# A change to a kernel

A Trainium2 kernel in Tile. Each change is traced through the code before it is run; then its result is given, and at the end why.

## The inputs

From the reference program:

~~~python
D_MODEL = 1024
BATCH = 1
SEQ = 512
DEPTH = 2
CTX_LEN = 256
GRID_W = 64
HEAD_DIM = 64
D_MIX = D_MODEL
NA_HEADS = D_MIX // (4 * HEAD_DIM)
NA_WIDTH = NA_HEADS * HEAD_DIM
CONV_CH = D_MIX // 4
WA_HEADS = D_MIX // (2 * HEAD_DIM)
WA_KV_HEADS = WA_HEADS // 4
WA_QW = WA_HEADS * HEAD_DIM
WA_KVW = WA_KV_HEADS * HEAD_DIM
NA_WIN_ROWS = 8
NA_WIN_COLS = 16
CONV_WIDTH = 3
WA_WINDOW = 128
WA_BLOCK = 128
FFN_DIM = 4 * D_MODEL
ROPE_BASE = 10000.0
EPS = 1e-6
NEG_INF = -1e30
IN_SPLITS = (NA_WIDTH, NA_WIDTH, NA_WIDTH, CONV_CH, CONV_CH, CONV_CH, WA_QW, WA_KVW, WA_KVW)
IN_OFF = tuple(int(v) for v in np.cumsum((0,) + IN_SPLITS))
IN_WIDTH = IN_OFF[-1]
kernel_name = "hymba_natten_shortconv_swa_prefix_dit"
_drawn_inputs = setup_inputs
def setup_inputs(seed: int = 0) -> dict:
    key = jax.random.key(seed)
    ks = jax.random.split(key, 21)
    f32 = jnp.float32
    def nrm(k, shape, s):
        return jax.random.normal(k, shape, f32) * s
    return {
        "x": nrm(ks[0], (BATCH, SEQ, D_MODEL), 1.0),
        "c": nrm(ks[1], (BATCH, D_MODEL), 1.0),
        "ctx": nrm(ks[2], (BATCH, CTX_LEN, D_MODEL), 1.0),
        "c_ctx": nrm(ks[3], (D_MODEL,), 1.0),
        "w_mod": nrm(ks[4], (DEPTH, D_MODEL, 6 * D_MODEL), 0.5 * D_MODEL ** -0.5),
        "b_mod": nrm(ks[5], (DEPTH, 6 * D_MODEL), 0.02),
        "g_norm1": 1.0 + nrm(ks[6], (DEPTH, D_MODEL), 0.02),
        "g_norm2": 1.0 + nrm(ks[7], (DEPTH, D_MODEL), 0.02),
        "w_in": nrm(ks[8], (DEPTH, D_MODEL, IN_WIDTH), D_MODEL ** -0.5),
        "na_q_gain": 1.0 + nrm(ks[9], (DEPTH, HEAD_DIM), 0.02),
        "na_k_gain": 1.0 + nrm(ks[10], (DEPTH, HEAD_DIM), 0.02),
        "na_rpb": nrm(ks[11], (DEPTH, NA_HEADS, 2 * NA_WIN_ROWS - 1, 2 * NA_WIN_COLS - 1), 0.1),
        "conv_w": nrm(ks[12], (DEPTH, CONV_WIDTH, CONV_CH), CONV_WIDTH ** -0.5),
        "conv_bias": nrm(ks[13], (DEPTH, CONV_CH), 0.02),
        "wa_q_gain": 1.0 + nrm(ks[14], (DEPTH, HEAD_DIM), 0.02),
        "wa_k_gain": 1.0 + nrm(ks[15], (DEPTH, HEAD_DIM), 0.02),
        "wa_sink": nrm(ks[16], (DEPTH, WA_HEADS), 0.5),
        "g_out": 1.0 + nrm(ks[17], (DEPTH, D_MIX), 0.02),
        "w_o": nrm(ks[18], (DEPTH, D_MIX, D_MODEL), D_MIX ** -0.5),
        "w_fc1": nrm(ks[19], (DEPTH, D_MODEL, FFN_DIM), D_MODEL ** -0.5),
        "w_fc2": nrm(ks[20], (DEPTH, FFN_DIM, D_MODEL), FFN_DIM ** -0.5),
    }
def setup_inputs(seed=0):
    import zlib
    import numpy as np
    out = dict(_drawn_inputs(seed))
    spreads = {}
    factors = {'g_norm1': 6.416,
     'g_norm2': 4.627,
     'na_q_gain': 8.0,
     'na_k_gain': 8.0,
     'na_rpb': 8.0,
     'conv_bias': 64.0,
     'wa_q_gain': 8.0,
     'wa_k_gain': 8.0,
     'wa_sink': 8.0,
     'g_out': 6.621}
    for name, (base, spread) in spreads.items():
        noise = np.random.default_rng([zlib.crc32(name.encode()), seed]).standard_normal(out[name].shape)
        drawn = base * np.exp(spread * noise) if base else spread * noise
        out[name] = __import__('jax').numpy.asarray(drawn.astype(out[name].dtype))
    for name, factor in factors.items():
        out[name] = (out[name] * factor).astype(out[name].dtype)
    return out
~~~

## The kernel

This version passes the check below. Parts that the changes do not touch are left out, as marked.

~~~python
import heapq
from contextlib import ExitStack
import concourse.bass as bass
import concourse.tile as tile
from concourse import mybir
from concourse._compat import with_exitstack
F32 = mybir.dt.float32
F32R = mybir.dt.float32r
AF = mybir.ActivationFunctionType
ALU = mybir.AluOpType
P = 128
D = 1024
KC = D // P
S = 512
C = 256
T = S + C
DEPTH = 2
HD = 64
EPS = 1e-6
# ... lines 20 to 22 left out
V_G1, V_G2, V_GO, V_CW, V_CB, V_NQ, V_NK, V_WQ, V_WK = 0, 8, 16, 24, 30, 32, 33, 34, 35
NV = 36
M_SH1, M_SC1, M_GT1, M_SH2, M_SC2, M_GT2 = 0, 8, 16, 24, 32, 40
SEGS = ((0, S), (S, T))
SEQ = 'KW, VW, QW(0), QW(1), NK(0), NV(0), NQ(0), QW(2), QW(3), NK(1), NV(1), NQ(1), *CV(0), *CV(1)'
ORDER = (2, 3, 0, 4, 5, 1)
NL, NS = 5, 3
# ... lines 30 to 34 left out
class _Model:
    def __init__(self):
        self.t = 0.0
        self.busy, self.uses, self.base, self.slots = {}, {}, {}, {}
        self.events, self.log = [], []
    @staticmethod
    def box(ap):
        dims = [list(d) for d in ap.ap]
        stride = dims[0][0]
        f0 = ap.offset % stride
        return ap.tensor.name, ap.offset // stride, dims[0][1], f0, f0 + sum((n - 1) * st for st, n in dims[1:]) + 1
    def ready(self, ap, eng, write):
        if ap.space == bass.MemoryType.DRAM:
            return 0.0
        name, p0, pn, f0, f1 = self.box(ap)
        r = self.base.get(name, 0.0)
        for (q0, qn, g0, g1, w, e, t) in self.uses.get(name, ()):
            if (w or write) and q0 < p0 + pn and p0 < q0 + qn and g0 < f1 and f0 < g1:
                if e != eng or w:
                    r = max(r, t + WAIT.get((e, eng), SEM))
        return r
    def note(self, ap, eng, write, t):
        if ap.space == bass.MemoryType.DRAM:
            return
        name, p0, pn, f0, f1 = self.box(ap)
        u = self.uses.setdefault(name, [])
        if write:
            u[:] = [x for x in u if not (p0 <= x[0] and x[0] + x[1] <= p0 + pn and f0 <= x[2] and x[3] <= f1)]
        u.append((p0, pn, f0, f1, write, eng, t))
    def last(self, ap):
        return max([x[6] for x in self.uses.get(ap.tensor.name, ())], default=0.0) + SEM
    def at(self, *aps):
        return max(self.ready(x, "PE", False) for x in aps)
    def place(self, eng, r, c):
        b = self.busy.setdefault(eng, [])
        while b and b[0][1] < self.t - 1000.0:
            b.pop(0)
        i = 0
        for i, (s0, s1) in enumerate(b):
            if s0 - r >= c:
                break
            r = max(r, s1)
        else:
            i = len(b)
# ... lines 79 to 81 left out
    def op(self, eng, c, outs, ins):
        r = max([self.t] + [self.ready(x, eng, False) for x in ins] + [self.ready(x, eng, True) for x in outs])
# ... lines 84 to 99 left out
        for _, _, f in sorted(self.log, key=lambda x: x[:2]):
# ... lines 101 to 107 left out
class _Engine:
# ... lines 109 to 122 left out
    def _cost(self, op, n, outs, ins, k):
# ... lines 124 to 132 left out
        if self._name == "Activation":
            acc = 93.0 if k.get("accum_out") is not None else 0.0
# ... lines 135 to 140 left out
class _Pool:
    def __init__(self, md, real, bufs):
        self._md, self._real, self._bufs = md, real, bufs
    def tile(self, shape, dt, name, tag, bufs=None):
        kw = {} if bufs is None else {"bufs": bufs}
        return self._md.fresh(self._real.tile(shape, dt, name=name, tag=tag, **kw), (id(self), tag), bufs or self._bufs)
class _Flag:
    def __init__(self, md):
        self.md, self.at = md, None
    def set(self, at=None):
        self.at = self.md.t if at is None else at
        heapq.heappush(self.md.events, self.at)
    def __call__(self):
        return self.at is not None and self.at <= self.md.t
class _Res:
    def __init__(self, md, n):
        self.md, self.free, self.later = md, n, []
    def need(self, k=1):
        def ok():
            self.free += sum(x[1] for x in self.later if x[0] <= self.md.t)
            self.later = [x for x in self.later if x[0] > self.md.t]
            return self.free >= k
        return ok
    def take(self, k=1):
        assert self.need(k)()
        self.free -= k
    def give(self, at=None, k=1):
        self.later.append((self.md.t if at is None else at, k))
        heapq.heappush(self.md.events, self.later[-1][0])
class _Order:
    def __init__(self, md):
        self.md, self.streams, self.seq = md, [], 0
    def spawn(self, gen, prio):
        self.seq += 1
        self.streams.append([prio, self.seq, gen, None])
        self.streams.sort(key=lambda x: x[:2])
    def run(self):
        md = self.md
        while self.streams:
# ... lines 180 to 194 left out
            if isinstance(v, float):
                st[3] = _Flag(md)
                st[3].set(v)
            else:
                st[3] = v
@with_exitstack
def hybrid_trunk(ctx: ExitStack, tc: tile.TileContext, a: dict, out: bass.AP):
    nc = tc.nc
    md = _Model()
    vec, act, pool, pe, dma = (_Engine(md, e, n) for e, n in (
        (nc.vector, "DVE"), (nc.scalar, "Activation"), (nc.gpsimd, "Pool"), (nc.tensor, "PE"), (nc.sync, "DMA")))
    cst = ctx.enter_context(tc.tile_pool(name="cst", bufs=1))
    xop = _Pool(md, ctx.enter_context(tc.tile_pool(name="xop", bufs=8)), 8)
# ... lines 208 to 213 stand in the diff
    PS = bass.MemoryType.PSUM
    psp = ctx.enter_context(tc.tile_pool(name="psp", bufs=8, space=PS))
    drp = ctx.enter_context(tc.tile_pool(name="drp", bufs=1, space=bass.MemoryType.DRAM))
    od = _Order(md)
    flag, res = (lambda: _Flag(md)), (lambda n: _Res(md, n))
    r_ps = res(8)
    r_pb, r_pt, r_g, r_l, r_mo, r_tb = res(3), res(2), res(16), res(NL), res(1), res(2)
    nc.scalar.preload_act_table_set("natural_log_exp_and_others")
    def const(name, shape, src=None):
        t = cst.tile(shape, F32, name=name, tag=name)
        if src is not None:
            dma.dma_start(t, src)
        return t
    def tmp(name):
        return tp.tile([P, T], F32, name=name, tag="tmp")
    def long(name):
        r_l.take()
        return lp.tile([P, T], F32, name=name, tag="long")
    def free(t):
        r_l.give(md.last(t))
    cond, ex = tmp("cond")[:, 0:KC * 32].rearrange("p (k n) -> p k n", k=KC), tmp("ex")[:, 0:KC * 32].rearrange("p (k n) -> p k n", k=KC)
    dma.dma_start(cond, a["cond"])
    vecs = const("vecs", [P, DEPTH, NV], a["vecs"])
    xs0 = []
    for k in range(KC):
        t = xop.tile([P, T], F32, name="x0", tag="xo")
        dma.dma_start(t, a["xT"][P * k:P * k + P, :])
        xs0.append(t)
    ident = const("ident", [P, P], a["ident"])
# ... lines 243 to 252 stand in the diff
    vec.reciprocal(ex, ex)
    vec.tensor_tensor(out=sil, in0=cond, in1=ex, op=ALU.mult)
    def late_constants():
        yield f_late
        for t, src in late:
            dma.dma_start(t, src)
        vec.tensor_scalar(out=nsink, in0=sinks, scalar1=-1.0, scalar2=None, op0=ALU.mult)
        for l in range(DEPTH):
            for i, v in enumerate((V_NQ, V_WQ)):
                vec.tensor_scalar(out=gq[:, l, i:i + 1], in0=vecs[:, l, v:v + 1], scalar1=-(HD ** -0.5), scalar2=None,
                                  op0=ALU.mult)
    f_late = flag()
    late = [(const(n, list(a[n].shape)), a[n]) for n in ("sinks", "cosT", "sinT", "wamask", "heads1")]
    sinks, cosT, sinT, wamask, heads1 = [t for t, _ in late]
# ... lines 267 to 323 stand in the diff
        act.activation(hi, raw, AF.Copy)
        pool.tensor_tensor(out=lo, in0=raw, in1=hi.bitcast(F32), op=ALU.subtract)
        return hi, lo
    def steps(ps, w, ah, al, s0, s1, ks, end=KC - 1, first=0):
        hi, lo = w
        for k in ks:
            kc = slice(P * k, P * k + P)
            yield md.at(hi, lo, ah[k][:, s0:s1], al[k][:, s0:s1])
            pe.matmul(ps, lhsT=hi[:, kc], rhs=ah[k][:, s0:s1], start=k == first, stop=False)
            pe.matmul(ps, lhsT=hi[:, kc], rhs=al[k][:, s0:s1], start=False, stop=False)
            pe.matmul(ps, lhsT=lo[:, kc], rhs=ah[k][:, s0:s1], start=False, stop=k == end)
    def bank(s0, s1):
        return psp.tile([P, 512], F32, name="psmm", tag="ps")[:, :s1 - s0]
    class Weights:
        def __init__(self):
            self.srcs, self.raw, self.split = [], [], []
        def add(self, *srcs):
            self.srcs += srcs
        def fetch(self):
            while self.srcs and len(self.raw) < 2:
                raw = wp.tile([P, KC * P], F32, name="wraw", tag="raw")
                dma.dma_start(raw, self.srcs.pop(0))
                self.raw.append(raw)
        def ahead(self):
            self.fetch()
            if self.raw:
                self.split.append(load_w(self.raw.pop(0)))
                self.fetch()
        def next(self):
            if not self.split:
                self.ahead()
            return self.split.pop(0)
    ws = Weights()
    def gemm(w, ah, al, seg, done):
        s0, s1 = seg
        yield r_ps.need()
        r_ps.take()
        ps = bank(s0, s1)
# ... lines 362 to 380 stand in the diff
            act.activation(acc[:, s0:s1], x[:, s0:s1], AF.Square)
        else:
            sq = tmp("sq")
            act.activation(sq[:, s0:s1], x[:, s0:s1], AF.Square)
            vec.tensor_tensor(out=acc[:, s0:s1], in0=acc[:, s0:s1], in1=sq[:, s0:s1], op=ALU.add)
    def split(hi, lo, t, eng):
        act.activation(hi, t, AF.Copy)
        eng.tensor_tensor(out=lo, in0=t, in1=hi.bitcast(F32), op=ALU.subtract)
    def room():
# ... lines 390 to 401 stand in the diff
            vec.scalar_tensor_tensor(out=t[:, s0:s1], in0=xs[k][:, s0:s1], scalar=amod[l][:, which, k, s:s + 1],
                                     in1=acc[:, s0:s1], op0=ALU.mult, op1=ALU.mult)
            act.activation(hs[k][:, s0:s1], t[:, s0:s1], AF.Identity, bias=b)
            if k % 2 == 0:
                vec.scalar_tensor_tensor(out=ls[k][:, s0:s1], in0=t[:, s0:s1], scalar=b,
                                         in1=hs[k][:, s0:s1].bitcast(F32), op0=ALU.add, op1=ALU.subtract)
            else:
                act.activation(t[:, s0:s1], t[:, s0:s1], AF.Identity, bias=b)
                pool.tensor_tensor(out=ls[k][:, s0:s1], in0=t[:, s0:s1], in1=hs[k][:, s0:s1].bitcast(F32),
                                   op=ALU.subtract)
            if k == 0:
                ready.set()
        if end:
            free(acc)
    def by_row(t):
        return t[:, 0:S].rearrange("p (r g j) -> p g r j", r=8, g=8)
    def by_group(t):
        return t[:, 0:S].rearrange("p (g r j) -> p g r j", g=8, r=8)
    def qk_norm(sq, qg, w, rope, segs, n, put):
        if rope:
            sw, t1 = tmp("sw"), tmp("t1")
            for q in range(4):
                dma.dma_start(sw[32 * (q ^ 1):32 * (q ^ 1) + 32, 0:S], qg[32 * q:32 * q + 32, 0:S])
            vec.tensor_tensor(out=t1[:, 0:S], in0=qg[:, 0:S], in1=cosT, op=ALU.mult)
# ... lines 426 to 432 stand in the diff
            vec.tensor_tensor(out=qg[:, :w], in0=qg[:, :w], in1=sq[:, :w], op=ALU.mult)
            put(qg)
        else:
            qn = tmp("qn")
            vec.tensor_tensor(out=by_group(qn), in0=by_row(qg), in1=by_row(sq), op=ALU.mult)
            if w > S:
                vec.tensor_tensor(out=qn[:, S:w], in0=qg[:, S:w], in1=sq[:, S:w], op=ALU.mult)
            put(qn)
        free(sq)
        free(qg)
    def q_stack(qn, w, res, ready):
        for j in range(2):
            q = gp.tile([P, T], F32R, name="qst", tag="g")
            a0, b0 = 64 * j, 64 * (1 - j)
            act.activation(q[a0:a0 + 64, :w], qn[a0:a0 + 64, :w], AF.Copy)
            pool.tensor_tensor(out=q[b0:b0 + 64, :w], in0=qn[a0:a0 + 64, :w],
                               in1=q[a0:a0 + 64, :w].bitcast(F32), op=ALU.subtract)
            res.append(q)
        ready.set(max(md.at(q) for q in res))
    def k_stack(kn, res, ready):
        kl = gp.tile([P, T], F32R, name="kl", tag="g")
        for j in range(2):
            kh = gp.tile([P, T], F32R, name="kh", tag="g")
# ... lines 456 to 461 left out
        ready.set(max(md.at(kh, kl) for kh, kl, _ in res))
    def v_stack(vt, res, ready):
# ... lines 464 to 466 left out
        for c0, c1 in ((0, 4), (4, 6)):
# ... lines 468 to 470 left out
            pt = psp.tile([P, 512], F32, name="psv", tag="ps")
            for c in range(c0, c1):
                pe.transpose(pt[:, P * (c - c0):P * (c - c0) + P], vt[:, P * c:P * c + P], ident)
            pv = pt.rearrange("p (c j d) -> p j c d", c=4, j=2)
            for j in range(2):
                src = pv[:, j, 0:c1 - c0, :]
                act.activation(vs[j][:, c0:c1, 0, :], src, AF.Copy)
                vec.tensor_tensor(out=vs[j][:, c0:c1, 1, :], in0=src, in1=vs[j][:, c0:c1, 0, :].bitcast(F32),
                                  op=ALU.subtract)
            r_ps.give(md.last(pt))
        free(vt)
        res.extend(vs)
        ready.set(md.at(*vs))
    def exp_norm(dst, src, mn, sink):
        sm = ap_.tile([P, 2], F32, name="sm", tag="sm", bufs=6)
        act.activation(dst, src, AF.Exp, bias=mn, scale=-1.0, accum_out=sm[:, 0:1])
        if sink is not None:
            act.activation(sm[:, 1:2], sink, AF.Exp, bias=mn, scale=-1.0)
            vec.tensor_tensor(out=sm[:, 0:1], in0=sm[:, 0:1], in1=sm[:, 1:2], op=ALU.add)
        vec.reciprocal(sm[:, 0:1], sm[:, 0:1])
        vec.tensor_scalar(out=dst, in0=dst, scalar1=sm[:, 0:1], scalar2=None, op0=ALU.mult)
    def split_pt(pt, n, dh, dl):
        src = pt[:, :P * n].rearrange("p (c q) -> p c q", c=dh.shape[1])
        act.activation(dh, src, AF.Copy)
        vec.tensor_tensor(out=dl, in0=src, in1=dh.bitcast(F32), op=ALU.subtract)
    def attention_streams(l, last, units, o_done):
        to_t, to_pv, st = [], [], {"left": 1}
        total = 6 * 2 * (2 if last else 3)
        tables = {}
# ... lines 500 to 513 stand in the diff
                for j in range(2):
                    un = units[u]
                    yield un["ready"]
                    if j == 0:
                        un["o"] = xop.tile([P, T], F32, name="o", tag="xo")
                    if u >= 2:
                        h = u - 2 + 4 * j
                        sink = nsink[:, l, h:h + 1]
                    else:
                        sink = None
                    q, (kh, kl, a0) = un["q"][j], un["k"][j]
                    def score(dst, qs, kc, n):
                        pe.matmul(dst, lhsT=q[:, qs], rhs=kh[:, kc:kc + n], start=True, stop=False)
                        pe.matmul(dst, lhsT=q[a0:a0 + 64, qs], rhs=kl[a0:a0 + 64, kc:kc + n], start=False, stop=True)
                    for pair in range(2):
                        for b in (2 * pair, 2 * pair + 1):
# ... lines 530 to 534 left out
                            yield r_pb.need()
                            r_pb.take()
# ... lines 537 to 539 left out
                            if u < 2:
                                ab, cd = 64 * (2 * b - 1), 64 * (2 * b + 1)
                                c0, c1 = (64 if b == 0 else 0), (448 if b == 3 else 512)
                                pcs = [(c0, ab + c0, 128 - c0), (128, S, 256), (384, cd, c1 - 384)]
                                red = [(sc[:, c0:c1], c0, c1)]
                            elif b == 0:
                                c0, c1 = 128, 640
                                pcs, red = [(0, 0, 128), (128, S, 256), (384, 128, 128)], [(sc, c0, c1)]
                            else:
                                c0, c1 = 0, (512 if b == 3 else 640)
# ... lines 550 to 593 left out
        def transposes():
            pts = None
            done = 0
            while done < total:
# ... lines 598 to 600 left out
                if pair == 2 or b % 2 == 0:
                    yield r_pt.need()
                    r_pt.take()
                    pts = (ap_.tile([P, 5, 256], F32R, name="pth", tag="pth"),
                           ap_.tile([P, 5, 256], F32R, name="ptl", tag="ptl"))
                pth, ptl = pts
                if pair == 2:
                    yield r_ps.need()
                    r_ps.take()
                    pt = psp.tile([P, 512], F32, name="pstc", tag="ps")
# ... lines 611 to 616 left out
                else:
# ... lines 618 to 625 left out
                    for part in parts:
# ... lines 627 to 639 left out
                        pt = psp.tile([P, 512], F32, name="pst", tag="ps")
# ... lines 641 to 649 left out
        def products():
            for _ in range(total):
# ... lines 652 to 673 left out
                if pair == 2:
                    vec.tensor_tensor(out=o[h0:h0 + 64, S:T], in0=po[0:64, 0:256], in1=t, op=ALU.add)
                elif u >= 2:
                    vec.tensor_tensor(out=o[h0:h0 + 64, 256 * pair:256 * pair + 256], in0=po[0:64, 0:256], in1=t,
                                      op=ALU.add)
                else:
                    d = o[h0:h0 + 64, 0:S].rearrange("p (r g j) -> p g r j", r=8, g=8)[:, 4 * pair:4 * pair + 4]
                    vec.tensor_tensor(out=d, in0=po[0:64, 0:256].rearrange("p (g r j) -> p g r j", g=4, r=8),
                                      in1=t.rearrange("p (g r j) -> p g r j", g=4, r=8), op=ALU.add)
                r_ps.give(md.last(po))
                r_pt.give(md.last(pth))
                if j == 1 and pair == (1 if last else 2):
                    un["free"]()
                    o_done[u].set()
            st["left"] = 0
        od.spawn(products(), 0)
        od.spawn(transposes(), 1)
        od.spawn(scores(), 2)
        od.spawn(load_tables(), 3)
        return st
    def start():
        acc = [long("acc") for s in range(2)]
        hh, hl = norm_tiles()
        rd = [flag() for _ in range(2)]
# ... lines 698 to 704 stand in the diff
        yield from modulation(l, 2)
        if l + 1 < DEPTH:
            yield from modulation(l + 1, 0)
    def main():
        h = start()
        x_dram = a["xT"]
        for l in range(DEPTH):
            last = l == DEPTH - 1
            w = S if last else T
            segs = SEGS[:1] if last else SEGS
            hh, hl, rd = h
            vc = lambda i, l=l: vecs[:, l, i:i + 1]
            units, o_done = [], [flag() for _ in range(6)]
            kw, vw = {"res": [], "f": flag(), "left": 4}, {"res": [], "f": flag()}
            for u in range(6):
                un = {"u": u, "q": [], "fq": flag()}
                if u < 2:
                    un["k"], un["v"], un["fk"], un["fv"] = [], [], flag(), flag()
                    un["free"] = lambda: r_g.give(None, 7)
                else:
                    un["k"], un["v"], un["fk"], un["fv"] = None, None, kw["f"], vw["f"]
                    un["free"] = (lambda: r_g.give(None, 7)) if u == 5 else (lambda: r_g.give(None, 2))
# ... lines 727 to 795 left out
            CV = lambda c: [(ch + c, segs, conv_evac(i, c), 2 if i == 0 else 0) for i, ch in enumerate((CVC, CVX, CVB))]
# ... lines 797 to 799 left out
            ws.add(*[a["w_in"][l, c[0]] for c in seq])
            ws.add(*[a["w_o"][l, n] for n in list(range(KC)) + list(range(NT, KC))])
            for g in range(4):
                ws.add(*[a["w_fc1"][l, KC * g + c] for c in range(KC)])
                ws.add(*[a["w_fc2"][l, g, n] for n in range(KC)])
            if not last:
                ws.add(*[a["w_fc2"][l, 3, n] for n in range(NT, KC)])
            od.spawn(mods(l), 4)
            att = attention_streams(l, last, units, o_done)
            oh, ol = [None] * KC, [None] * KC
            f_o = [flag() for _ in range(3)]
            def group(gi, os_, base, n, flags, f):
                acc = None
                for i, fl in enumerate(flags):
                    yield fl
                    if acc is None:
                        yield r_l.need()
                        acc = long("acc")
# ... lines 818 to 824 stand in the diff
                            r_g.take(2)
                            oh[base + i] = gp.tile([P, T], F32R, name="oh", tag="g")
                            ol[base + i] = gp.tile([P, T], F32R, name="ol", tag="g")
                        yield from room()
                        vec.scalar_tensor_tensor(out=o[:, s0:s1], in0=o[:, s0:s1], scalar=vc(V_GO + base + i),
                                                 in1=acc[:, s0:s1], op0=ALU.mult, op1=ALU.mult)
                        split(oh[base + i][:, s0:s1], ol[base + i][:, s0:s1], o[:, s0:s1],
                              vec if i % 2 == 0 else pool)
                free(acc)
                f.set()
            od.spawn(group(0, lambda i: units[i]["o"], 0, 256, o_done[0:2], f_o[0]), 3)
            od.spawn(group(1, lambda i: o_cv[i], 2, 256, [f_cv, f_cv], f_o[1]), 3)
            od.spawn(group(2, lambda i: units[2 + i]["o"], 4, 512, o_done[2:6], f_o[2]), 3)
            ws.fetch()
            yield rd[0]
            late = None
            for i, (chunk, sg, done, nl) in enumerate(seq):
                wt = ws.next()
                if late is None:
                    ws.ahead()
# ... lines 845 to 861 left out
            xs, acc = [None] * KC, long("acc")
            def x_gemm(wt, n, seg, begun=None):
                s0, s1 = seg
                s = 0 if s0 < S else 1
                if xs[n] is None:
                    xs[n] = xop.tile([P, T], F32, name="x1", tag="xo")
# ... lines 868 to 870 left out
                def done(ps, s0, s1):
                    vec.scalar_tensor_tensor(out=xs[n][:, s0:s1], in0=ps, scalar=modc[l][:, M_GT1 + n, s:s + 1],
                                             in1=xr[:, s0:s1], op0=ALU.mult, op1=ALU.add)
                    add_square(acc, xs[n], s0, s1, n == 0)
                    free(xr)
                if begun is None:
                    yield from gemm(wt, oh, ol, seg, done)
                else:
                    yield from steps(begun, wt, oh, ol, s0, s1, (2, 3), 3, 4)
                    done(begun, s0, s1)
                    r_ps.give(md.last(begun))
            wsegs = ((0, 256), (256, S)) if last else SEGS
            hh, hl = norm_tiles()
            rd = [flag() for _ in wsegs]
            yield r_ps.need(2)
            r_ps.take(2)
            s0, s1 = wsegs[0]
            pp = [bank(s0, s1) for _ in range(2)]
            ww = [ws.next(), ws.next()]
            for i in range(2):
                yield from steps(pp[i], ww[i], oh, ol, s0, s1, (4, 5, 6, 7), 3, 4)
            yield f_o[0]
# ... lines 893 to 899 stand in the diff
                yield from x_gemm(ww[i], i, wsegs[1])
                ws.ahead()
            for n in range(2, KC):
                wt = ws.next()
                if n > 2:
# ... lines 905 to 916 stand in the diff
            dst = out if last else x_dram
            for g in range(4):
                gh, gl = [None] * KC, [None] * KC
                yield r_g.need(16)
                r_g.take(16)
                def f_evac(c):
                    def done(ps, s0, s1):
                        if gh[c] is None:
                            gh[c] = gp.tile([P, T], F32R, name="gh", tag="g")
                            gl[c] = gp.tile([P, T], F32R, name="gl", tag="g")
                        rl, sq = tmp("rl"), tmp("sqf")
                        act.activation(rl[:, s0:s1], ps, AF.Relu)
                        act.activation(gh[c][:, s0:s1], rl[:, s0:s1], AF.Square)
                        vec.tensor_tensor(out=sq[:, s0:s1], in0=rl[:, s0:s1], in1=rl[:, s0:s1], op=ALU.mult)
                        vec.tensor_tensor(out=gl[c][:, s0:s1], in0=sq[:, s0:s1], in1=gh[c][:, s0:s1].bitcast(F32),
                                          op=ALU.subtract)
                    return done
                c0 = 0
                if g == 0:
                    ww = [ws.next(), ws.next()]
                    for i in range(2):
                        yield rd[i]
# ... lines 939 to 942 left out
                    c0 = 2
                for c in range(c0, KC):
# ... lines 945 to 947 left out
                    for sg in segs:
                        yield from gemm(wt, hh, hl, sg, f_evac(c))
                lastg = g == 3
                if lastg and not last:
                    h_next, l_next = norm_tiles()
                    rd_next = [flag() for _ in SEGS]
                    yield r_l.need()
                    acc = long("acc")
                def f2_evac(n):
                    def done(ps, s0, s1):
                        s = 0 if s0 < S else 1
                        vec.scalar_tensor_tensor(out=xs[n][:, s0:s1], in0=ps, scalar=modc[l][:, M_GT2 + n, s:s + 1],
                                                 in1=xs[n][:, s0:s1], op0=ALU.mult, op1=ALU.add)
                        if lastg:
                            dma.dma_start(dst[P * n:P * n + P, s0:s1], xs[n][:, s0:s1])
                            if not last:
                                add_square(acc, xs[n], s0, s1, n == 0)
                    return done
                split_tail = lastg and not last
                for n in range(KC):
                    wt = ws.next()
                    ws.ahead()
# ... lines 970 to 976 stand in the diff
                        ws.ahead()
                        yield from gemm(wt, gh, gl, SEGS[1], f2_evac(n))
                    od.spawn(nrm(1), 0)
                    h = (h_next, l_next, rd_next)
                r_g.give(None, 16)
    with tc.manual_schedule():
        od.spawn(modulation(0, 0), 0)
        od.spawn(late_constants(), 1)
        od.spawn(main(), 5)
        od.run()
        md.emit()
def _layout(inp):
    import numpy as np
    f = np.float32
    x, ctx = inp["x"][0], inp["ctx"][0]
    a = {"xT": np.concatenate([x.T, ctx.T], axis=1)}
    cond = np.zeros((P, KC, 32), f)
    cond[:, :, 0] = inp["c"][0].reshape(KC, P).T
    cond[:, :, 1] = inp["c_ctx"].reshape(KC, P).T
    a["cond"] = cond
    a["ident"] = np.eye(P, dtype=f)
    hperm = np.concatenate([np.arange(0, 16), np.arange(32, 48), np.arange(16, 32), np.arange(48, 64)])
    cperm = np.concatenate([hperm, 64 + hperm])
    qperm = np.concatenate([np.concatenate([64 * h + hperm, 64 * (h + 4) + hperm]) for h in range(4)])
    operm = np.concatenate([np.arange(512)] + [512 + 64 * h + np.arange(64) for h in (0, 4, 1, 5, 2, 6, 3, 7)])
    vecs = np.zeros((P, DEPTH, NV), f)
    for l in range(DEPTH):
        vecs[:, l, V_G1:V_G1 + 8] = inp["g_norm1"][l].reshape(8, P).T
        vecs[:, l, V_G2:V_G2 + 8] = inp["g_norm2"][l].reshape(8, P).T
        vecs[:, l, V_GO:V_GO + 8] = inp["g_out"][l][operm].reshape(8, P).T
        vecs[:, l, V_CW:V_CW + 6] = inp["conv_w"][l].reshape(3, 2, P).transpose(2, 0, 1).reshape(P, 6)
        vecs[:, l, V_CB:V_CB + 2] = inp["conv_bias"][l].reshape(2, P).T
        for i, n, pm in ((V_NQ, "na_q_gain", None), (V_NK, "na_k_gain", None), (V_WQ, "wa_q_gain", hperm), (V_WK, "wa_k_gain", hperm)):
            g = inp[n][l] if pm is None else inp[n][l][pm]
            vecs[:, l, i] = np.concatenate([g, g])
# ... lines 1012 to 1018 stand in the diff
    a["w_fc1"] = inp["w_fc1"].reshape(DEPTH, KC, P, 32, P).transpose(0, 3, 2, 1, 4).reshape(DEPTH, 32, P, KC * P)
    a["w_fc2"] = inp["w_fc2"].reshape(DEPTH, 4, KC, P, KC, P).transpose(0, 1, 4, 3, 2, 5).reshape(DEPTH, 4, KC, P, KC * P)
    t = np.arange(S)
    inv = (f(10000.0) ** (-np.arange(16, dtype=f) / f(16))).astype(f)
    ang_r = ((t // 64).astype(f)[:, None] * inv[None]).astype(f)
    ang_c = ((t % 64).astype(f)[:, None] * inv[None]).astype(f)
    ang = np.concatenate([ang_r, ang_c], axis=1).T
    co, si = np.cos(ang).astype(f), np.sin(ang).astype(f)
# ... lines 1027 to 1034 stand in the diff
    wm[:, 0:128] = np.where(j >= i, 0.0, NEG)
    wm[:, 512:640] = np.where(j <= i, 0.0, NEG)
    a["wamask"] = wm
    nm = np.zeros((3, P, 512), f)
    cols = np.arange(64)
# ... lines 1040 to 1055 stand in the diff
def kernel(**inputs):
    import numpy as np
    import concourse.bacc as bacc
    from concourse.bass_utils import run_bass_kernel_spmd
    arrays = _layout({k: np.asarray(v) for k, v in inputs.items()})
    nc = bacc.Bacc("TRN2", target_bir_lowering=False, num_devices=1, dynamic_dma_scratch_size=1024)
    aps = {k: nc.dram_tensor(f"in_{k}", v.shape, F32, kind="ExternalInput").ap() for k, v in arrays.items()}
    out = nc.dram_tensor("out_xT", (D, S), F32, kind="ExternalOutput").ap()
    with tile.TileContext(nc) as tc:
        hybrid_trunk(tc, aps, out)
    r = run_bass_kernel_spmd(nc, [{f"in_{k}": v for k, v in arrays.items()}], core_ids=[0])
    got = r.results[0]["out_xT"]
    return np.ascontiguousarray(got.T).reshape(1, S, D)
~~~

## The check

Each version is built for the chip and then run in the instruction-level simulator with its race detector on. The run must end, and the outputs must be finite and agree with the reference within bounds. A version can fail by a data race, a semaphore race, a deadlock, NaN or inf, wrong values, a read of memory that it has not written, or a refusal by the build. The simulator fills memory that was never written with NaN and refuses most reads of bytes that still belong to an earlier tile. Tile gives a tile its slot at its first write; tiles of one tag take their slots in the order in which the code first writes them, while other ready work may be reordered; a deadlock over slots is found when the kernel is built.

## Change 1, to the kernel above

~~~diff
--- before.py
+++ after.py
@@ -208,6 +208,7 @@
     hp = _Pool(md, ctx.enter_context(tc.tile_pool(name="hp", bufs=16)), 16)
     gp = ctx.enter_context(tc.tile_pool(name="gp", bufs=16))
     wp = _Pool(md, ctx.enter_context(tc.tile_pool(name="wp", bufs=2)), 2)
+    rwp = _Pool(md, ctx.enter_context(tc.tile_pool(name="rwp", bufs=1)), 1)
     lp = ctx.enter_context(tc.tile_pool(name="lp", bufs=NL))
     tp = _Pool(md, ctx.enter_context(tc.tile_pool(name="tp", bufs=NS)), NS)
     ap_ = _Pool(md, ctx.enter_context(tc.tile_pool(name="ap", bufs=2)), 2)
@@ -243,10 +244,8 @@
     bmod = const("bmod", [P, DEPTH, 96], a["bmod"])
     eps = const("eps", [P, 1])
     nc.vector.memset(eps, EPS)
-    ones = {}
-    for n in (D, 512, 256):
-        ones[n] = const(f"ones{n}", [P, P])
-        nc.vector.memset(ones[n], -0.5 / n)
+    ones = const("ones", [P, P])
+    nc.vector.memset(ones, -0.5)
     sil = const("sil", [P, KC, 32])
     act.activation(ex, cond, AF.Exp, scale=-1.0)
     vec.tensor_scalar(out=ex, in0=ex, scalar1=1.0, scalar2=None, op0=ALU.add)
@@ -267,57 +266,61 @@
     nsink, gq = const("nsink", [P, DEPTH, 8]), const("gq", [P, DEPTH, 2])
     modc = [const(f"modc{l}", [P, 48, 2]) for l in range(DEPTH)]
     amod = [const(f"amod{l}", [P, 2, KC, 2]) for l in range(DEPTH)]
-    f_mod = {(l, i): flag() for l in range(DEPTH) for i in range(3)}
+    f_mod = {(l, i, j): flag() for l in range(DEPTH) for i in range(3) for j in range(2)}
     def modulation(l, third):
         first = l == 0 and third == 0
         yield r_mo.need()
         r_mo.take()
-        yield r_ps.need()
-        r_ps.take()
-        ps = psp.tile([P, 512], F32, name="psm", tag="ps")
-        q = []
-        for i in range(4 * KC):
-            while len(q) < (16 if first else 2) and i + len(q) < 4 * KC:
-                k, j = divmod(i + len(q), 4)
+        q, ahead = [], [(half, k) for half in range(2) for k in range(KC)]
+        for half in range(2):
+            yield r_ps.need()
+            r_ps.take()
+            ps = psp.tile([P, 512], F32, name="psm", tag="ps")[:, 0:256]
+            for k in range(KC):
+                while ahead and len(q) < (KC if first else 2):
+                    src = a["w_mod"][(l, third) + ahead.pop(0)]
+                    if first:
+                        yield r_g.need(2)
+                        r_g.take(2)
+                        wm = [gp.tile([P, 2, 256], F32, name="wm0", tag="g") for _ in range(2)]
+                        for i in range(2):
+                            dma.dma_start(wm[i], src[:, 2 * i:2 * i + 2, :])
+                    else:
+                        wm = wp.tile([P, 4, 256], F32, name="wm", tag="wm")
+                        dma.dma_start(wm, src)
+                        wm = [wm[:, 0:2, :], wm[:, 2:4, :]]
+                    q.append(wm)
+                wm = q.pop(0)
+                yield md.at(*wm)
+                for j in range(4):
+                    pe.matmul(ps[32 * j:32 * j + 32, :], lhsT=sil[:, k, :], rhs=wm[j // 2][:, j % 2, :], start=k == 0,
+                              stop=k == KC - 1)
                 if first:
-                    yield r_g.need()
-                    r_g.take()
-                    wm = gp.tile([P, 512], F32, name="wm0", tag="g")
-                else:
-                    wm = wp.tile([P, 512], F32, name="wm", tag="wm", bufs=3)
-                dma.dma_start(wm, a["w_mod"][l, third * 4 + j, :, k, :])
-                q.append(wm)
-            k, j = divmod(i, 4)
-            wm = q.pop(0)
-            yield md.at(wm)
-            pe.matmul(ps[32 * j:32 * j + 32, :], lhsT=sil[:, k, :], rhs=wm, start=k == 0, stop=k == KC - 1)
-            if first:
-                r_g.give()
-                if i == 0:
+                    r_g.give(k=2)
                     f_late.set()
-        row = wp.tile([P, 512], F32, name="row", tag="wm", bufs=3)
-        vec.tensor_copy(row, ps)
-        r_ps.give(md.last(ps))
-        yield md.at(row)
-        yield r_ps.need()
-        r_ps.take()
-        pt = psp.tile([P, 512], F32, name="psmt", tag="ps")
-        for m in range(4):
-            pe.transpose(pt[:, P * m:P * m + P], row[:, P * m:P * m + P], ident)
-        c0 = third * 16
-        for j in range(4):
-            dst = modc[l][:, c0 + 4 * j:c0 + 4 * j + 4, :]
-            vec.tensor_tensor(out=dst, in0=pt.rearrange("p (m j s) -> p j m s", m=4, j=4)[:, j, :, 0:2],
-                              in1=bmod[:, l, 2 * (c0 + 4 * j):2 * (c0 + 4 * j) + 8].rearrange("p (m s) -> p m s", s=2),
-                              op=ALU.add)
-        which, col, g = {0: (0, M_SC1, V_G1), 2: (1, M_SC2, V_G2)}.get(third, (None, 0, 0))
-        if which is not None:
-            for s in range(2):
-                vec.scalar_tensor_tensor(out=amod[l][:, which, :, s], in0=modc[l][:, col:col + 8, s], scalar=1.0,
-                                         in1=vecs[:, l, g:g + 8], op0=ALU.add, op1=ALU.mult)
-        f_mod[l, third].set()
+            row = rwp.tile([P, 256], F32, name="row", tag="row")
+            vec.tensor_copy(row, ps)
+            r_ps.give(md.last(ps))
+            yield md.at(row)
+            yield r_ps.need()
+            r_ps.take()
+            pt = psp.tile([P, 512], F32, name="psmt", tag="ps")
+            for m in range(2):
+                pe.transpose(pt[:, P * m:P * m + P], row[:, P * m:P * m + P], ident)
+            pv = pt[:, 0:256].rearrange("p (m i j s) -> p i j m s", m=2, i=2, j=2)
+            for i in range(2):
+                c = third * 16 + 8 * i + 4 * half
+                vec.tensor_tensor(out=modc[l][:, c:c + 4, :].rearrange("p (j m) s -> p j m s", j=2), in0=pv[:, i, :, :, 0:2],
+                                  in1=bmod[:, l, 2 * c:2 * c + 8].rearrange("p (j m s) -> p j m s", j=2, m=2), op=ALU.add)
+            which, col, g = {0: (0, M_SC1, V_G1), 2: (1, M_SC2, V_G2)}.get(third, (None, 0, 0))
+            if which is not None:
+                col, g, c = col + 4 * half, g + 4 * half, slice(4 * half, 4 * half + 4)
+                for s in range(2):
+                    vec.scalar_tensor_tensor(out=amod[l][:, which, c, s], in0=modc[l][:, col:col + 4, s], scalar=1.0,
+                                             in1=vecs[:, l, g:g + 4], op0=ALU.add, op1=ALU.mult)
+            f_mod[l, third, half].set()
+            r_ps.give(md.last(pt))
         r_mo.give()
-        r_ps.give(md.last(pt))
     def load_w(raw):
         hi = wp.tile([P, KC * P], F32R, name="whi", tag="whi")
         lo = wp.tile([P, KC * P], F32R, name="wlo", tag="wlo")
@@ -362,19 +365,19 @@
         yield from steps(ps, w, ah, al, s0, s1, range(KC))
         done(ps, s0, s1)
         r_ps.give(md.last(ps))
-    def rstd(r, t, ps):
-        act.activation(r, ps, AF.Ln, bias=eps, scale=-2.0)
+    def rstd(r, t, ps, n):
+        act.activation(r, ps, AF.Ln, bias=eps, scale=-2.0 / n)
         act.activation(r, r, AF.Exp, scale=-0.5)
-        act.activation(t, r, AF.Square)
-        vec.scalar_tensor_tensor(out=t, in0=ps, scalar=-0.5 * EPS, in1=t, op0=ALU.add, op1=ALU.mult)
+        act.activation(t, r, AF.Square, scale=n ** -0.5)
+        vec.scalar_tensor_tensor(out=t, in0=ps, scalar=-0.5 * EPS * n, in1=t, op0=ALU.add, op1=ALU.mult)
         vec.scalar_tensor_tensor(out=r, in0=t, scalar=1.5, in1=r, op0=ALU.add, op1=ALU.mult)
-    def row_rstd(acc, s0, s1, lhsT):
+    def row_rstd(acc, s0, s1, n):
         yield md.at(acc[:, s0:s1])
         yield r_ps.need()
         r_ps.take()
         ps = psp.tile([P, 512], F32, name="psr", tag="ps")
-        pe.matmul(ps[:, :s1 - s0], lhsT=lhsT, rhs=acc[:, s0:s1], start=True, stop=True)
-        rstd(acc[:, s0:s1], tmp("t")[:, s0:s1], ps[:, :s1 - s0])
+        pe.matmul(ps[:, :s1 - s0], lhsT=heads1 if n == HD else ones, rhs=acc[:, s0:s1], start=True, stop=True)
+        rstd(acc[:, s0:s1], tmp("t")[:, s0:s1], ps[:, :s1 - s0], n)
         r_ps.give(md.last(ps))
     def add_square(acc, x, s0, s1, first):
         if first:
@@ -390,12 +393,12 @@
         yield md.start_of("DVE", 600.0) - 700.0
     def norm_tiles():
         return [[hp.tile([P, T], F32R, name=nm, tag="h") for _ in range(KC)] for nm in ("hh", "hl")]
-    def norm(l, which, xs, acc, hs, ls, s, seg, need, ready, end):
+    def norm(l, which, xs, acc, hs, ls, s, seg, ready, end):
         s0, s1 = seg
-        yield from row_rstd(acc, s0, s1, ones[D])
-        yield need
+        yield from row_rstd(acc, s0, s1, D)
         sh = M_SH1 if which == 0 else M_SH2
         for k in range(KC):
+            yield f_mod[l, 2 * which, k // 4]
             yield from room()
             t = tmp("tn")
             b = modc[l][:, sh + k, s:s + 1]
@@ -426,7 +429,7 @@
             pool.tensor_tensor(out=sw[:, 0:S], in0=sw[:, 0:S], in1=sinT, op=ALU.mult)
             pool.tensor_tensor(out=qg[:, 0:S], in0=t1[:, 0:S], in1=sw[:, 0:S], op=ALU.add)
         for (s0, s1) in segs:
-            yield from row_rstd(sq, s0, s1, heads1)
+            yield from row_rstd(sq, s0, s1, HD)
         yield r_g.need(n)
         r_g.take(n)
         if rope:
@@ -500,14 +503,15 @@
         def load_tables():
             for u in range(2):
                 for j in range(2):
-                    rp = ap_.tile([P, 512], F32, name="rp", tag="rp", bufs=1)
+                    rp = ap_.tile([P, 2, P], F32, name="rp", tag="rp", bufs=1)
                     dma.dma_start(rp, a["rpb"][l, 2 * u + j])
                     for b in (0, 1, 3):
                         yield r_tb.need()
                         r_tb.take()
                         tb = ap_.tile([P, 512], F32, name="tb", tag="tb")
                         dma.dma_start(tb, a["namask"][(0, 1, 1, 2)[b]])
-                        pool.tensor_tensor(out=tb, in0=tb, in1=rp, op=ALU.subtract)
+                        loc = tb.rearrange("p (c k) -> p c k", c=4)[:, 0:4:3, :]
+                        pool.tensor_tensor(out=loc, in0=loc, in1=rp, op=ALU.subtract)
                         tables[u, j, b] = tb
         def scores():
             for u in ORDER:
@@ -698,7 +702,7 @@
         for s, (s0, s1) in enumerate(SEGS):
             for k in range(KC):
                 add_square(acc[s], xs0[k], s0, s1, k == 0)
-            od.spawn(norm(0, 0, xs0, acc[s], hh, hl, s, SEGS[s], f_mod[0, 0], rd[s], True), 0)
+            od.spawn(norm(0, 0, xs0, acc[s], hh, hl, s, SEGS[s], rd[s], True), 0)
         return hh, hl, rd
     def mods(l):
         yield from modulation(l, 1)
@@ -818,7 +822,7 @@
                     add_square(acc, os_(i), 0, w, i == 0)
                 os_ = [os_(i) for i in range(len(flags))]
                 for (s0, s1) in segs:
-                    yield from row_rstd(acc, s0, s1, ones[n])
+                    yield from row_rstd(acc, s0, s1, n)
                     for i, o in enumerate(os_):
                         if s0 == 0:
                             yield r_g.need(2)
@@ -893,7 +897,7 @@
             for i in range(2):
                 yield from steps(pp[i], ww[i], oh, ol, s0, s1, (0, 1), 3, 4)
             yield f_o[1]
-            yield f_mod[l, 1]
+            yield f_mod[l, 1, 1]
             for i in range(2):
                 yield from x_gemm(ww[i], i, wsegs[0], pp[i])
             for i in range(2):
@@ -905,12 +909,12 @@
                     ws.ahead()
                 for sg in wsegs[:2 if n < NT else 1]:
                     yield from x_gemm(wt, n, sg)
-            od.spawn(norm(l, 1, xs, acc, hh, hl, 0, wsegs[0], f_mod[l, 2], rd[0], False), 0)
+            od.spawn(norm(l, 1, xs, acc, hh, hl, 0, wsegs[0], rd[0], False), 0)
             for n in range(NT, KC):
                 wt = ws.next()
                 ws.ahead()
                 yield from x_gemm(wt, n, wsegs[1])
-            od.spawn(norm(l, 1, xs, acc, hh, hl, 0 if last else 1, wsegs[1], f_mod[l, 2], rd[1], True), 0)
+            od.spawn(norm(l, 1, xs, acc, hh, hl, 0 if last else 1, wsegs[1], rd[1], True), 0)
             r_g.give(None, 16)
             if not last:
                 x_dram = drp.tile([D, T], F32, name="x_dram", tag="xd")
@@ -970,7 +974,7 @@
                     for sg in (segs[:1] if split_tail and n >= NT else segs):
                         yield from gemm(wt, gh, gl, sg, f2_evac(n))
                 if split_tail:
-                    nrm = lambda s: norm(l + 1, 0, xs, acc, h_next, l_next, s, SEGS[s], f_mod[l + 1, 0], rd_next[s], s == 1)
+                    nrm = lambda s: norm(l + 1, 0, xs, acc, h_next, l_next, s, SEGS[s], rd_next[s], s == 1)
                     od.spawn(nrm(0), 0)
                     for n in range(NT, KC):
                         wt = ws.next()
@@ -1012,7 +1016,8 @@
     a["vecs"] = vecs
     a["bmod"] = np.repeat(inp["b_mod"].reshape(DEPTH, 48, P).transpose(2, 0, 1), 2, axis=2)
     a["sinks"] = np.broadcast_to(inp["wa_sink"][None], (P, DEPTH, 8))
-    a["w_mod"] = inp["w_mod"].reshape(DEPTH, KC, P, 12, 512).transpose(0, 3, 2, 1, 4)
+    a["w_mod"] = inp["w_mod"].reshape(DEPTH, KC, P, 3, 2, 2, 2, 256).transpose(0, 3, 5, 1, 2, 4, 6, 7).reshape(
+        DEPTH, 3, 2, KC, P, 4, 256)
     iperm = np.concatenate([np.arange(P * WAQ), P * WAQ + qperm, P * WAK + cperm, P * WAV + np.arange(P)])
     a["w_in"] = inp["w_in"][:, :, iperm].reshape(DEPTH, KC, P, 18, P).transpose(0, 3, 2, 1, 4).reshape(DEPTH, 18, P, KC * P)
     a["w_o"] = inp["w_o"][:, operm].reshape(DEPTH, KC, P, KC, P).transpose(0, 3, 2, 1, 4).reshape(DEPTH, KC, P, KC * P)
@@ -1027,8 +1032,8 @@
     a["cosT"] = np.concatenate([co, co, co, co], axis=0)
     a["sinT"] = np.concatenate([-si, si, -si, si], axis=0)
     h1 = np.zeros((P, P), f)
-    h1[:64, :64] = -0.5 / HD
-    h1[64:, 64:] = -0.5 / HD
+    h1[:64, :64] = -0.5
+    h1[64:, 64:] = -0.5
     a["heads1"] = h1
     i, j = np.arange(P)[:, None], np.arange(P)[None, :]
     wm = np.zeros((P, 640), f)
@@ -1040,16 +1045,16 @@
     start = np.clip(cols - 8, 0, 48)
     ok = (cols[None, :] >= start[:, None]) & (cols[None, :] < start[:, None] + 16)
     gg, rr, jj = np.arange(P) // 64, np.arange(P) % 64 // 8, np.arange(P) % 8
-    rp = np.zeros((DEPTH, 4, P, 512), f)
+    rp = np.zeros((DEPTH, 4, P, 2, P), f)
     dr = rr[None, :] - rr[:, None] + 7
-    for off, col in ((-1, 0), (1, 384)):
+    for i, (off, col) in enumerate(((-1, 0), (1, 384))):
         qc, kc = 8 * gg + jj, 8 * (gg + off) + jj
         for kind, b in ((0, 0), (1, 1), (2, 3)):
             kk = 16 * b + kc
             good = ok[16 * b + qc][:, np.clip(kk, 0, 63)] & ((kk >= 0) & (kk < 64))[None, :]
             nm[kind, :, col:col + P] = np.where(good, 0.0, NEG)
         dc = np.clip(kc[None, :] - qc[:, None], -15, 15) + 15
-        rp[..., col:col + P] = inp["na_rpb"][:, :, dr, dc]
+        rp[..., i, :] = inp["na_rpb"][:, :, dr, dc]
     a["namask"] = nm
     a["rpb"] = rp
     return {k: np.ascontiguousarray(v, dtype=f) for k, v in a.items()}
~~~

### Trace

1. Hunks in order.
   - Pools: new pool `rwp`, one slot, tag "row".
   - `ones`: three 512-byte constants become one, filled with -0.5.
   - `f_mod`: keys gain a half index.
   - `modulation`: two halves of 256 columns, tiles `wm0` (tag "g"), `wm` `[P,4,256]` with two slots, and `row` in `rwp`. One bank is taken for `ps` and one for `pt` in each half.
   - `rstd`/`row_rstd`: take `n`, and the scale moves out of the matrix.
   - `norm`: the wait on `need` moves into the k loop as `yield f_mod[l, 2 * which, k // 4]`.
   - `rp`: becomes `[P,2,P]`, subtracted only at column blocks 0 and 3.
   - `main`: waits on `f_mod[l, 1, 1]`.
   - `_layout`: `w_mod`, `heads1` and `rpb` change.

2. Space. `wm` goes from 3×2048 to 2×4096 (+2048), `row` adds 1024, `ones` gives back 1024 and `rp` gives back 1024. The net is +1024 bytes per partition.
   - Visible constants come to about 11488.
   - `xop` 24576, `hp` 49152, `gp` 49152, weights 24576, `wm` 8192, `row` 1024, `lp` 15360, `tp` 9216.
   - `ap` printed tags: `pth`/`ptl` 20480, `tb` 4096, `rp` 1024, `sm` about 192.
   - That is 218528. The score tiles behind `r_pb` are in left-out lines; at 640 floats and three slots they would add 7680, giving 226208. Against 229376 less the 1024 scratch, 228352, that fits. The total cannot be fully formed, so no refusal is shown.

3. `w_mod` layout. A column is third·2048 + A·1024 + B·512 + C·256 + n. The transpose `(0, 3, 5, 1, 2, 4, 6, 7)` gives (depth, third, B, k, P, A, C, 256), so half = B and j = 2A+C. Quadrant j of `ps` then holds chunks third·16 + 8A + 4·half + 2C + m. The view `"p (m i j s) -> p i j m s"` has i=A, j=C, s=32, and the destination `c = third * 16 + 8 * i + 4 * half` is split `(j m)`. For third 0, half 1, i=1 this is chunks 12..15, which are SC1 4..7. `amod` reads `col + 4 * half` = 12..15. The values agree.

4. Accumulation in `ps`. Each `pe.matmul(ps[32 * j:32 * j + 32, :]` starts at k=0 in its own quadrant. The Trainium skill's PSUM page says `first_mm` clears only the bank × the quadrants written, so the four groups do not disturb each other. The operand is 256 wide inside one bank.

5. rstd arithmetic. ps = -0.5·sum, so scale -2/n gives the mean. t = r²/n, and (ps − 0.5·EPS·n)·r²/n equals the former term. `scale=n ** -0.5` enters before Square, giving r²/n. `heads1` at -0.5 with n=64 matches. `heads1` is a late constant, loaded before head norms just as earlier.

6. Table. `tb.rearrange("p (c k) -> p c k", c=4)[:, 0:4:3, :]` selects blocks 0 and 3, columns 0 and 384, where `rp` formerly had nonzero values. Blocks 1 and 2 had zeros subtracted. The result is identical.

7. Slot counts in the first modulation. `r_g.need(2)` eight times uses 16 tiles of `gp`. Half 0, k=0 then gives two and the next loop iteration takes two for half 1, k=0. At the end all 16 are returned. Bank counts: each half takes `ps`, gives it, takes `pt`, gives it. Balanced. `row` with one slot is rewritten in half 1 after the transposes of half 0, ordered by its release.

8. The other third flags. Layer norm 2 reads `M_SH2` from third 1; `yield f_mod[l, 1, 1]` comes after half 0 of the same stream, so both halves are emitted. `M_GT2` belongs to third 2 and is read only after fc1 and fc2 have started, well after norm's k=7 if that is emitted.

9. Does the moved wait keep readers behind writers? `norm` still does `if k == 0: ready.set()`. Formerly all eight k tiles followed without a modulation wait, paced only by `room()`, about 700 ns ahead of the DVE. The reader is `steps`: `yield md.at(hi, lo, ah[k][:, s0:s1], al[k][:, s0:s1])`. `ready` takes `self.base.get(name, 0.0)` and the recorded uses, so a tile nobody has written yields no visible wait, and the matmul is logged. The lockstep held because `hs[k+1]` was emitted before `hs[k]` was finished.

10. Running layer 0. Half 0 sets `f_mod[0, 0, 0]`; norm emits k=0, sets `rd[0]`, and goes on to k=1,2,3. `main` is past `yield rd[0]` and follows k=0..3 as those tiles finish. At k=4 norm stops on `f_mod[0, 0, 1]`. That flag needs half 1's eight loads of 128·4·256·4 = 512 KiB, 4 MiB in all, issued as half 0's slots free and behind the two `wraw` loads. At the 436 GB/s fabric ceiling of the DMA page this is at least 9.6 µs, plus about 2.4 µs for the weights.

11. Time for k=0..3. VectorE costs about 0.69 µs per 512-wide two-input op and 0.42 µs for the 256-wide segment. Twelve such ops are roughly 6.6 µs, with ScalarE near 7 µs in parallel and three `tmp` slots stretching this to perhaps 9 µs. So `main` arrives at k=4 likely before norm has written `hh[4]`, `hl[4]`. Nothing printed stops it: `rd` has one flag per segment, not per half.

12. Consequence. The matmul reading `hh[4]` is logged before the activation that writes it, in a tile never written in layer 0. Lines 84 to 99, 180 to 194 and 845 to 861 are left out, and a guard for unwritten tiles could stand there. Later layers run modulation long ahead, so they are not exposed.

13. Weighing. Layout, arithmetic, banks and slots close. The open fault is the early `ready.set()` combined with the wait at k=4, dependent on modelled timing. The forecast is a read of tiles not yet written in layer 0, with moderate confidence, since the estimate is within a few microseconds.

Verdict before the run: it reads memory that it has not written, or goes out of bounds (chance of passing: 42 in 100).

### Result

The version read memory that it had not written, or went out of bounds.

~~~text
RuntimeError: Attempt to read data for sbuf tensor hh_142 (id: 55) accessed memory that's uninitialized
~~~

## Trying a fix

Step 12 found it. `hh_142` is a `hh` tile from `norm_tiles`; 142 and id 55 are labels, not sizes. The moved `f_mod` wait set it off. All three `norm` callers share `ready.set()`, so it must follow the last possible stop, including the stop at `k // 4` equal to 1.

~~~diff
--- before.py
+++ after.py
@@ -413,5 +413,5 @@
                 pool.tensor_tensor(out=ls[k][:, s0:s1], in0=t[:, s0:s1], in1=hs[k][:, s0:s1].bitcast(F32),
                                    op=ALU.subtract)
-            if k == 0:
+            if k == KC - 1:
                 ready.set()
         if end:
~~~

The flag now comes after all eight `hs` and `ls` tiles of a segment are logged, so `md.at` sees their writes. `norm` still begins on the first modulation half. No slot, bank or byte count changes. `norm` waits on nothing that the waiting `main` must supply, so a deadlock looks unlikely. The remaining risks are the shifted modelled order and a hidden fault in left-out lines; both seem small. Chance of passing: 85 in 100.

The patched version passed the check.

The pass confirms the late `ready.set()`, in the simulator only, not on a chip. It adds more order than needed: each reader now waits until all eight `hs` and `ls` tiles of its segment are logged. `steps` still lets an unwritten tile through.

- "All three `norm` callers": four calls are printed, one in `start`, three in `main`.
- - "it must follow the last possible stop": a wait per tile in `steps` would also do.

## Why change 1 failed

The rule, from the code and the message: a read must be emitted after its write, since `ready` starts from `self.base.get(name, 0.0)` and looks only at recorded uses.

Before the change, `yield need` waited for the whole third ahead of the loop, so only `room()` paced the tiles.

A chip would be harmed too (not run): the matmul stands first in program order and would multiply whatever the slot held.

The trace in hindsight. The forecast before the first run was right. Steps 9, 10 and 12 decided it and hold: the early flag, the later stop, and no wait for an unwritten tile. Recounted: half 1 is 8 × 512 KiB = 4 MiB, 9.6 µs at 436 GB/s; the two weight loads 1 MiB, 2.4 µs; twelve VectorE ops about 6.7 µs; step 2's sum, without any further tiles of the left-out lines, 226208 bytes, below 228352.

The message names a `hh` tile but not its `k`, so `hh[4]` in step 12 is inferred from the code. Step 11's 9 µs is a guess, step 2's score tiles rest on left-out lines, and step 12's view of later layers was not tested alone: the patched version moves the flag in every layer.

The failing run settles step 12's doubt about a hidden guard, since none stopped the read, and step 2's about a refusal, since the build went through.

To carry over. When a wait on a producer is moved into its loop, check each flag set before the loop ends: a consumer released by the first iteration needs something that keeps each read emitted after its tile's write, such as a wait per tile or a flag set after the last of them, because a timing lookup of a tile with no recorded write may return no wait.
